# A change to a kernel

A Trainium2 kernel in raw Bass. Each change is traced through the code before it is run; then its result is given, and at the end why.

## The inputs

From the reference program:

~~~python
D_MODEL = 1024
BATCH = 1
SEQ = 256
DEPTH = 2
GRID_W = 64
CTX_LEN = 256
DIFF_HEADS = D_MODEL // 256
DIFF_QK_DIM = 64
DIFF_V_DIM = 2 * DIFF_QK_DIM
DIFF_WIDTH = DIFF_HEADS * DIFF_V_DIM
GLA_HEADS = D_MODEL // 256
GLA_DK = 64
GLA_DV = 128
GLA_WIDTH = GLA_HEADS * GLA_DV
GLA_GATE_RANK = 16
GLA_GATE_NORMALIZER = 16.0
GLA_CHUNK = 64
MIX_WIDTH = DIFF_WIDTH + GLA_WIDTH
Q_BLOCK = 128
ROPE_THETA = 10000.0
D_FF = 2816
N_EXPERTS = 8
TOP_K = 2
N_DENSE = (DEPTH + 1) // 2
N_MOE = DEPTH // 2
N_MOD = 6
EPS = 1e-6
IN_SIZES = (2 * DIFF_HEADS * DIFF_QK_DIM, 2 * DIFF_HEADS * DIFF_QK_DIM, DIFF_WIDTH, GLA_HEADS * GLA_DK, GLA_HEADS * GLA_DK, GLA_WIDTH, GLA_WIDTH, 2 * GLA_GATE_RANK)
IN_OFFSETS = tuple(int(o) for o in np.cumsum(IN_SIZES)[:-1])
N_IN = int(sum(IN_SIZES))
kernel_name = 'hybrid_diffattn_gla_moe_dit_block'
_drawn_inputs = setup_inputs
def setup_inputs(seed: int = 0) -> dict:
    key = jax.random.key(seed)
    ks = jax.random.split(key, 24)
    f32 = jnp.float32
    nrm = lambda k, shape, s: jax.random.normal(k, shape, f32) * s
    gain = lambda k, shape: 1.0 + 0.02 * jax.random.normal(k, shape, f32)
    return {
        'x': nrm(ks[0], (BATCH, SEQ, D_MODEL), 1.0),
        'c': nrm(ks[1], (BATCH, D_MODEL), 1.0),
        'ctx': nrm(ks[2], (BATCH, CTX_LEN, D_MODEL), 1.0),
        'c_ctx': nrm(ks[3], (D_MODEL,), 1.0),
        'w_mod': nrm(ks[4], (DEPTH, D_MODEL, N_MOD * D_MODEL), 0.5 * D_MODEL ** -0.5),
        'b_mod': nrm(ks[5], (DEPTH, N_MOD * D_MODEL), 0.02),
        'g_pre_mix': gain(ks[6], (DEPTH, D_MODEL)),
        'g_post_mix': gain(ks[7], (DEPTH, D_MODEL)),
        'g_pre_ffn': gain(ks[8], (DEPTH, D_MODEL)),
        'g_post_ffn': gain(ks[9], (DEPTH, D_MODEL)),
        'w_in': nrm(ks[10], (DEPTH, D_MODEL, N_IN), D_MODEL ** -0.5),
        'gla_gate_w2': nrm(ks[11], (DEPTH, 2, GLA_GATE_RANK, GLA_HEADS * GLA_DK), GLA_GATE_RANK ** -0.5),
        'gla_gate_b': nrm(ks[12], (DEPTH, 2, GLA_HEADS * GLA_DK), 0.1),
        'diff_lambda': nrm(ks[13], (DEPTH, 4, DIFF_QK_DIM), 0.1),
        'diff_subln': gain(ks[14], (DEPTH, DIFF_V_DIM)),
        'gla_onorm': gain(ks[15], (DEPTH, GLA_DV)),
        'w_out': nrm(ks[16], (DEPTH, MIX_WIDTH, D_MODEL), MIX_WIDTH ** -0.5),
        'ffn_w1': nrm(ks[17], (N_DENSE, D_MODEL, D_FF), D_MODEL ** -0.5),
        'ffn_w3': nrm(ks[18], (N_DENSE, D_MODEL, D_FF), D_MODEL ** -0.5),
        'ffn_w2': nrm(ks[19], (N_DENSE, D_FF, D_MODEL), D_FF ** -0.5),
        'router': nrm(ks[20], (N_MOE, D_MODEL, N_EXPERTS), D_MODEL ** -0.5),
        'moe_w1': nrm(ks[21], (N_MOE, N_EXPERTS, D_MODEL, D_FF), D_MODEL ** -0.5),
        'moe_w3': nrm(ks[22], (N_MOE, N_EXPERTS, D_MODEL, D_FF), D_MODEL ** -0.5),
        'moe_w2': nrm(ks[23], (N_MOE, N_EXPERTS, D_FF, D_MODEL), D_FF ** -0.5),
    }
def setup_inputs(seed=0):
    import zlib
    import numpy as np
    out = dict(_drawn_inputs(seed))
    spreads = {}
    factors = {'g_pre_mix': 3.208,
     'g_post_mix': 4.336,
     'g_post_ffn': 5.976,
     'diff_lambda': 2.978,
     'diff_subln': 4.358,
     'gla_onorm': 3.93}
    for name, (base, spread) in spreads.items():
        noise = np.random.default_rng([zlib.crc32(name.encode()), seed]).standard_normal(out[name].shape)
        drawn = base * np.exp(spread * noise) if base else spread * noise
        out[name] = __import__('jax').numpy.asarray(drawn.astype(out[name].dtype))
    for name, factor in factors.items():
        out[name] = (out[name] * factor).astype(out[name].dtype)
    return out
~~~

## The kernel

This version passes the check below. Parts that the changes do not touch are left out, as marked.

~~~python
from contextlib import ExitStack
import concourse.bass as bass
from concourse import mybir
F32 = mybir.dt.float32
F32R = mybir.dt.float32r
I32 = mybir.dt.int32
ACT = mybir.ActivationFunctionType
ALU = mybir.AluOpType
X_AXIS = mybir.AxisListType.X
P = 128
D_MODEL, CTX, LAT, DEPTH = 1024, 256, 256, 2
T = CTX + LAT
TILES = T // P
KT = D_MODEL // P
# ... lines 15 to 27 left out
RING = 3
# ... lines 29 to 31 left out
OUT_UNITS = D_MODEL // 256
# ... lines 33 to 37 left out
STAGE_UNITS = {"mod_a": MOD_A, "in": IN_F + IN_K, "mod_b": MOD_UNITS - MOD_A, "out": OUT_UNITS,
               "up": UP_UNITS, "down": DOWN_UNITS, "moe": EXPERTS * EXPERT_UNITS}
def unit_numbers():
    at, n = {}, 0
    for stage in STAGES:
# ... lines 43 to 45 left out
U, N_UNITS = unit_numbers()
C_IDENT, C_TRI, C_UPPER, C_ONES, C_PERM, C_IOTA = 0, 128, 384, 512, 640, 768
C_SELC, C_EPS, C_DESC, N_CONST = 1024, 1026, 1027, 1040
# ... lines 49 to 52 left out
def token_tiles(l, stage):
    return range(TILES) if l == 0 or stage == "mix" else range(CTX // P, TILES)
def mod_unit(l, j):
    return U["mod_a", l] + j if j < MOD_A else U["mod_b", l] + j - MOD_A
def mod_steps(units):
    steps = [[("mod",) + u] + ([("modx",) + units[n - 1]] if n else []) for n, u in enumerate(units)]
    return steps + [[("modx",) + units[-1]]]
def beside(l, stage):
# ... lines 61 to 65 left out
    return {n * step: here for n, here in enumerate(mod_steps(units))}
def sides(l):
# ... lines 68 to 72 left out
def expert_steps():
    steps, m = [], 0
    for c in range(FC + 2):
# ... lines 76 to 79 left out
        if c >= 2:
            here["down"] = m
# ... lines 82 to 87 left out
def attn_items(l):
    return [(h, t) for t in token_tiles(l, "out") for h in range(HEADS)]
def gla_items(l):
    return [(h, t) for t in token_tiles(l, "out") for h in range(HEADS)]
def psum_jobs():
    out = []
    for l in range(DEPTH):
        if l == 0:
            out += [key for here in mod_steps([(0, j) for j in range(MOD_A)]) for key in here]
        out += [("T", l, "mix", k) for k in range(KT)]
# ... lines 98 to 105 left out
        for i in range(n + 2):
            if i < n:
                out += [("S", l, i, 0), ("S", l, i, 1)]
            out += beside(l, "att").get(2 * i, [])
# ... lines 110 to 113 left out
            out += beside(l, "att").get(2 * i + 1, [])
# ... lines 115 to 118 left out
        for i in range(m + 1):
            if i < m:
                out.append(("M", l, i))
            out += beside(l, "gla").get(2 * i, [])
            if i >= 1:
                out.append(("OG", l, i - 1))
        out += [("GB", l, 0, s, h) for s in sides(l) for h in range(2)]
        out += [("MT", l, f) for f in range(KT)]
        out += [("Y", l, u, g) for u in range(OUT_UNITS) for g in range(2 if l == 0 else 1)]
        out += [("GB", l, 1, s, h) for s in sides(l) for h in range(2)]
        out += [("T", l, "ffn", k) for k in range(KT)]
# ... lines 130 to 135 left out
    return {key: n for n, key in enumerate(out)}
# ... lines 137 to 140 left out
A_X = 18432
A_ACTT = 22528
A_GATE = 30720
A_V, A_GV, A_GG, A_GQ, A_GK = 34816, 36864, 38912, 40960, 41984
A_GL, A_GT, A_OD, A_GLRT = 43008, 45056, 47104, 49152
A_CONST = 49664
# ... lines 147 to 153 left out
def release_points():
    at = {}
    for l in range(DEPTH):
        for j in range(MOD_UNITS):
            at[mod_unit(l, j)] = ("job", JOBS["mod", l, j])
        for u in range(IN_F):
            at[U["in", l] + u] = ("job", JOBS["F", l, 2 * u + 1])
        for u in range(IN_K):
            at[U["in", l] + IN_F + u] = ("job", JOBS["K", l, u, 1])
        for u in range(OUT_UNITS):
            at[U["out", l] + u] = ("job", JOBS["Y", l, u, 1 if l == 0 else 0])
    for j in range(UP_UNITS):
        at[U["up", 0] + j] = ("job", JOBS["GU", 0, j, 1])
    for i in range(DOWN_UNITS):
        at[U["down", 0] + i] = ("tile", 2 * i + 1) if i < DOWN_UNITS - 1 else ("job", JOBS["D", 0, TILES - 1, 1])
    return at
RELEASE = release_points()
PASSES = ((0, 0), (0, 1), (1, 0))
HALVES = (slice(0, UNIT // 2), slice(UNIT // 2, UNIT))
def n_keys(t):
    return CTX if t < CTX // P else T
# ... lines 175 to 179 left out
def build(nc, ctx, units, x_in, ctx_in, const_in, cols_in, wsm_in, gw2_in, lam_in, rope_in, out):
# ... lines 181 to 193 left out
    X = at("X", A_X, [P, TILES, D_MODEL])
    act_hi = at("act_hi", A_ACTT, [P, KT, T], F32R)
    act_lo = at("act_lo", A_ACTT + 4096, [P, KT, T], F32R)
    gexp = at("gexp", A_ACTT, [P, 4, 4, T])
    y_ffn = at("y_ffn", A_ACTT, [P, TILES, D_MODEL])
    gate = at("gate", A_GATE, [P, 2, 2, D_MODEL])
    qT = at("qT", A_GATE, [P, HEADS, T])
    kT = at("kT", A_GATE + 2048, [P, HEADS, T])
# ... lines 202 to 208 left out
    gqT = at("gqT", A_GQ, [P, 2, T])
    gkT = at("gkT", A_GK, [P, 2, T])
    gl = at("gl", A_GL, [P, TILES, T])
    zabs = at("zabs", A_GT, [P, TILES, T])
    GT = at("GT", A_GT, [P, 4, T])
    klT = at("klT", A_GL, [P, 4, TILES, P])
    gla_junk = at("gla_junk", A_GT, [P, P])
    probs = at("probs", A_GL, [P, 2, 2, T])
    probsT = at("probsT", A_GL + 2048, [P, 2, T])
    att_junk = at("att_junk", A_GL + 3072, [P, P])
    rope = at("rope", A_GL + 3584, [P, 2, LAT])
    hf = at("hf", A_GL, [P, RING, T])
# ... lines 221 to 228 left out
    glrT = at("glrT", A_GLRT, [33, T])
    const = at("const", A_CONST, [P, N_CONST])
    cols = at("cols", A_COLS, [P, N_COLS])
    wsm = at("wsm", A_WSM, [P, 576])
    gw2 = at("gw2", A_GW2, [33, T])
    Am = at("Am", A_AM, [P, 2, 2, P])
    ffnT = at("ffnT", A_AT, [P, FT, T])
    ffn_hi = at("ffn_hi", A_ATS, [P, 2, T], F32R)
    ffn_lo = at("ffn_lo", A_ATS + 1024, [P, 2, T], F32R)
    ffn_sil = at("ffn_sil", A_SIL, [P, 2, T])
# ... lines 239 to 254 left out
    ssq, std, rstd = stat("ssq", 4), stat("std", 4), stat("rstd", 4)
# ... lines 256 to 264 left out
    row_max, neg_max, row_sum, row_inv = (at(n, stat_at[0] + 8 * i, [P, 2, 2]) for i, n in
                                          enumerate(("row_max", "neg_max", "row_sum", "row_inv")))
    stat_at[0] += 32
    neg_lam, lam_sum, lam_exp = stat("neg_lam", 2), stat("lam_sum", 4), stat("lam_exp", 4)
# ... lines 269 to 275 left out
    ident, ones = const[:, C_IDENT:C_IDENT + P], const[:, C_ONES:C_ONES + P]
    tri = const[:, C_TRI:C_TRI + 2 * P]
    eps = const[:, C_EPS:C_EPS + 1]
    sems = {}
    def sem(name):
# ... lines 281 to 288 stand in the diff
    emptied = [sem(f"emptied{b}") for b in range(BANKS)]
    def bank(key):
        return psum[:, JOBS[key] % BANKS, :]
    def wait_filled(eng, key):
        eng.wait_ge(filled, JOBS[key] + 1)
    def wait_copied(eng, key):
        eng.wait_ge(emptied[JOBS[key] % BANKS], JOBS[key] // BANKS + 1)
# ... lines 296 to 298 left out
    def wait_released(eng, n):
        kind, count = RELEASE[n]
        eng.wait_ge(filled if kind == "job" else sem("down_tiles"), count + 1)
    def esem(name, tau):
        return sem(f"e_{name}{tau}")
    def wait_expert_unit_used(eng, e, m):
        before = m < 0
        m %= EXPERT_UNITS
        for c, here in enumerate(STEPS):
            for name, unit, chunk in (("half", here.get("up", (-1,))[0], c), ("up", here.get("up", (-1,))[-1], c),
                                      ("down", here.get("down", -1), c - 2)):
# ... lines 310 to 321 left out
    weights, acts = (w_hi, w_lo), (act_hi, act_lo)
    y_mix_of, y_ffn_of, y_moe_of = (lambda t: y_mix[:, t, :]), (lambda t: y_ffn[:, t, :]), (lambda t: y_moe[:, t - 2, :])
    block = ctx.enter_context(nc.Block())
    @block.sync
    def _(sp):
# ... lines 327 to 337 left out
            load(n % RING, min(n, N_UNITS - 1))
        sp.wait_ge(sem("x_ffn1"), 2)
        sp.dma_start(out[0].rearrange("(t p) d -> p t d", p=P), X[:, CTX // P:TILES, :]).then_inc(stored, 16)
# ... lines 341 to 346 stand in the diff
        pool.wait_ge(sem("zeros"), 2)
        for l in range(DEPTH):
            if l == 1:
                pool.wait_ge(filled, JOBS["T", 1, "mix", 0] + 1)
            pool.dma_start(rope[:, :, :], rope_in).then_inc(rope_loaded, 16)
# ... lines 352 to 357 stand in the diff
        def split_upto(n):
            while split[0] <= min(n, U["moe", 1] - 1):
                i = split[0]
                act.wait_ge(arrived[i % RING], 16 * (i // RING + 1))
                if i >= RING:
                    wait_released(act, i - RING)
                for part in HALVES:
                    act.activation(w_hi[:, i % RING, part], raw[:, i % RING, part], ACT.Copy).then_inc(hi_ready, 1)
                split[0] += 1
        def copy_out(key, dst, src, scale=1.0):
# ... lines 368 to 374 stand in the diff
        act.dma_start(wsm[:, :], wsm_in).then_inc(loaded, 16)
# ... lines 376 to 381 stand in the diff
            act.activation(c_cols[:, :, 2 * i], c_act[:, 8 * i:8 * i + 8], ACT.Copy).then_inc(sem("c_hi"), 1)
        def mod_step(kind, l, j):
            if kind == "mod":
                split_upto(mod_unit(l, j) + 2)
                if (l, j) != (0, 0):
                    wait_filled(act, ("modx", l, j - 1) if j else ("modx", l - 1, MOD_UNITS - 1))
                copy_out(("mod", l, j), mod_row[:, :], bank(("mod", l, j))[0:4, 0:256])
        def beside_item(l, stage, place):
            for key in beside(l, stage).get(place, ()):
                mod_step(*key)
        def gates_on_all(l, w):
            for s in sides(l):
# ... lines 394 to 412 stand in the diff
            w = 0 if stage == "mix" else 1
            act.wait_ge(sem(f"scale{l}"), 4 * (w + 1))
            for k in range(KT):
                key = ("T", l, stage, k)
                wait_filled(act, key)
                sides = halves(l, stage)
                if k >= RING and len(sides) == 2:
                    act.wait_ge(sem(f"act_lo_{stage}{l}"), k - RING + 1)
                for s in sides:
                    dst = h2T[:, k, :] if len(sides) == 1 else hf[:, k % RING, s * 256:(s + 1) * 256]
# ... lines 423 to 431 stand in the diff
            for t in range(TILES):
                wait_filled(act, ("Z", l, t))
                act.activation(zabs[:, t, :], bank(("Z", l, t)), ACT.Abs).then_inc(sem(f"zabs{l}"), 1)
            for t in range(TILES):
                act.wait_ge(sem(f"zabs{l}"), t + 1)
                act.activation(zabs[:, t, :], zabs[:, t, :], ACT.Exp, scale=-1.0).then_inc(done, 1)
            act.wait_ge(done, TILES)
            for t in range(TILES):
                act.activation(zabs[:, t, :], zabs[:, t, :], ACT.Ln, bias=const[:, C_ONES:C_ONES + 1]).then_inc(done, 1)
        def gate_exps(l, dp):
            done = sem(f"gexp{l}")
            act.wait_ge(sem(f"gsub{l}"), 2 * dp + 2)
            act.activation(gexp[:, 1, dp, :], gexp[:, 0, dp, :], ACT.Exp, scale=-1.0).then_inc(done, 1)
            act.activation(gexp[:, 2, dp, :], gexp[:, 2, dp, :], ACT.Exp).then_inc(done, 1)
# ... lines 446 to 451 stand in the diff
                split_upto(U["in", l] + u + 2)
                for f in (2 * u, 2 * u + 1):
                    dst = (qT[:, f, :] if f < 4 else kT[:, f - 4, :] if f < 8 else
# ... lines 455 to 457 left out
            for u in range(IN_K):
                split_upto(U["in", l] + IN_F + u + 2)
# ... lines 460 to 469 left out
            for dp in range(4):
                wait_copied(act, ("G", l, dp))
                act.activation(gexp[:, 3, dp, :], GT[:, dp, :], ACT.Exp).then_inc(sem(f"gexp{l}"), 1)
        def attention(l):
            items = attn_items(l)
            n = len(items)
            for i in range(n + 2):
                if i < n:
# ... lines 478 to 481 left out
                    for j in range(2):
                        act.activation(probs[:, b, j, 0:keys], bank(("S", l, i, j))[:, 0:keys], ACT.Exp,
# ... lines 484 to 497 left out
                if i >= 2:
                    key, (h, t) = ("O", l, i - 2), items[i - 2]
                    wait_filled(act, key)
                    act.activation(od[:, t, h * P:(h + 1) * P], bank(key)[:, 0:P], ACT.Copy)
# ... lines 502 to 507 left out
        def head_std(l, dst, src, last):
            t0 = 4 * token_tiles(l, "out")[0]
            wait_copied(act, last)
            act.activation(dst[:, t0:16], src[:, t0:16], ACT.Sqrt, bias=eps, scale=1.0 / VD).then_inc(sem(f"head_std{l}"), 1)
        def gla(l):
            for dp in range(4):
                copy_out(("KT", l, dp), klT[:, dp, :, :].rearrange("p t n -> p (t n)"), bank(("KT", l, dp)))
            t0 = token_tiles(l, "out")[0]
            act.activation(gg[:, t0:TILES, :], gg[:, t0:TILES, :], ACT.Silu).then_inc(sem(f"gg_silu{l}"), 1)
            for i, (h, t) in enumerate(gla_items(l)):
# ... lines 518 to 520 left out
                act.activation(og[:, t, h * P:(h + 1) * P], bank(key)[:, 0:P], ACT.Copy)
# ... lines 522 to 526 left out
        def merged(l):
            lo = token_tiles(l, "out")[0] * P
            for f in range(KT):
                key = ("MT", l, f)
                wait_filled(act, key)
                if f >= RING:
                    act.wait_ge(sem(f"act_lo_out{l}"), f - RING + 1)
# ... lines 534 to 541 stand in the diff
                for g in range(2 if l == 0 else 1):
                    key, t = ("Y", l, u, g), 2 * g if l == 0 else 2
                    copy_out(key, y_mix[:, t:t + 2, u * 256:(u + 1) * 256], bank(key).rearrange("p (t n) -> p t n", t=2))
            act.wait_ge(sem(f"act_lo_out{l}"), KT)
            mean_square("post", l, "mix", token_tiles(l, "out"), y_mix_of, lambda t: y_junk[:, :],
                        lambda n: wait_copied(act, key))
            gates_on_all(l, 1)
        def dense_ffn():
            for j in range(UP_UNITS):
                split_upto(U["up", 0] + j + 2)
                key = ("GU", 0, j, 0)
                wait_filled(act, key)
                if j >= 2:
# ... lines 555 to 561 stand in the diff
                    act.wait_ge(sem("down_tiles"), f - 1)
                act.activation(ffn_hi[:, f % 2, :], ffnT[:, f, :], ACT.Copy).then_inc(sem("ffn_hi"), 1)
            for t in range(TILES):
                for h in range(2):
                    key = ("D", 0, t, h)
                    copy_out(key, y_ffn[:, t, h * 512:(h + 1) * 512], bank(key))
            mean_square("post", 0, "ffn", range(TILES), y_ffn_of, lambda t: y_junk[:, :], lambda n: wait_copied(act, key))
        for l in range(DEPTH):
            if l == 0:
# ... lines 571 to 580 stand in the diff
            in_projection(l)
            attention(l)
            head_std(l, od_std, od_ssq, ("O", l, len(attn_items(l)) - 1))
            gla(l)
# ... lines 585 to 587 left out
            norm(l, "ffn")
            modulated(l, "ffn")
            if l == 0:
                dense_ffn()
        for q in range(4):
            key = ("H2", q)
            wait_filled(act, key)
            act.activation(h2_hi[:, q // 2, (q % 2) * 512:(q % 2 + 1) * 512], bank(key), ACT.Copy).then_inc(sem("h2_hi"), 1)
        act.wait_ge(sem("top_gap"), 1)
        act.activation(rt[:, 4:6], rt[:, 4:6], ACT.Exp).then_inc(sem("top_exp"), 1)
        wait_copied(act, ("POS",))
        def split_expert(e, start, stop):
            for m in range(start, stop):
                n = U["moe", 1] + m
                act.wait_ge(arrived[n % RING], e * (16 * EXPERT_UNITS // RING) + 16 * (n // RING + 1))
                wait_expert_unit_used(act, e, m - RING)
                for part in HALVES:
                    act.activation(w_hi[:, n % RING, part], raw[:, n % RING, part], ACT.Copy).then_inc(hi_ready, 1)
        def gathered(e, tau):
            for b in range(2):
                act.wait_ge(esem("gather", tau), e * 4 + (b + 1))
                act.activation(xt_hi[:, 4 * b:4 * b + 4, tau, :], psum[:, b, :].rearrange("p (k n) -> p k n", n=P),
                               ACT.Copy).then_inc(esem("xt_hi", tau), 1)
# ... lines 611 to 613 left out
        with act.Fori(0, EXPERTS) as e:
# ... lines 615 to 621 left out
            def copy_selT(tau):
                act.wait_ge(esem("selT", tau), e + 1)
                act.activation(selT[:, tau, :, :], psum[:, TURN_BANK, 0:256].rearrange("p (t n) -> p t n", t=2),
                               ACT.Copy).then_inc(esem("selT_copy", tau), 1)
            def turned(c, tau):
                act.wait_ge(esem("turn", tau), e * FC + (c + 1))
                if c >= 2:
                    act.wait_ge(esem("down", tau), (e + 1) * FC + (c - 1))
                act.activation(eT_hi[:, tau, c % 2, :], psum[:, TURN_BANK, 0:256], ACT.Copy).then_inc(esem("eT_hi", tau), 1)
            def output(tau):
                act.wait_ge(esem("down", tau), (e + 2) * FC)
                if tau:
                    act.wait_ge(esem("scatter", 0), (e + 1) * 4)
                for h in range(2):
                    act.activation(ey_hi[:, h * 512:(h + 1) * 512], psum[:, 4 + 2 * tau + h, :], ACT.Copy).then_inc(
# ... lines 637 to 654 left out
        mean_square("post", 1, "ffn", (2, 3), y_moe_of, lambda t: y_junk[:, :], lambda n: None)
    @block.vector
    def _(dve):
        steps = [0]
        def link(ins):
            steps[0] += 1
            ins.then_inc(sem("dve_step"), 1)
            dve.wait_ge(sem("dve_step"), steps[0])
        split = [0]
        def split_upto(n):
            while split[0] <= min(n, U["moe", 1] - 1):
                i = split[0]
                for half, part in enumerate(HALVES):
                    dve.wait_ge(hi_ready, 2 * i + half + 1)
                    ins = dve.tensor_tensor(w_lo[:, i % RING, part], raw[:, i % RING, part],
                                            w_hi[:, i % RING, part].bitcast(F32), ALU.subtract)
                ins.then_inc(lo_ready, 1)
                split[0] += 1
# ... lines 673 to 679 stand in the diff
            dve.wait_ge(sem("lam_exp"), 1)
            for l in range(DEPTH):
                dve.scalar_tensor_tensor(neg_lam[:, l:l + 1], lam_exp[:, 2 * l + 1:2 * l + 2], LAM_INIT[l],
                                         lam_exp[:, 2 * l:2 * l + 1], ALU.subtract, ALU.subtract)
                ins = dve.tensor_scalar(sub_gain[:, l:l + 1], cols[:, V_LAYER + l * V_STRIDE + V_SUB:][:, 0:1],
                                        1.0 - LAM_INIT[l], None, ALU.mult)
            ins.then_inc(sem("lam_ready"), 1)
        dve.wait_ge(sem("c_hi"), 2)
# ... lines 688 to 696 stand in the diff
            dst = modc[:, l, field, k:k + 2, :]
            two_sides = lambda at: cols[:, base + at:][:, 0:2].unsqueeze(2).to_broadcast([P, 2, 2])
            empties(dve.tensor_tensor(dst, bank(key)[:, 0:4].rearrange("p (k s) -> p k s", k=2), two_sides(V_BMOD + 2 * j),
                                      ALU.add), key)
            w, part = divmod(field, 3)
            if part:
                wait_copied(dve, key)
            if part == 1:
                dve.scalar_tensor_tensor(dst, dst, 1.0, two_sides((V_GPM, V_GPF)[w] + k), ALU.add,
                                         ALU.mult).then_inc(sem(f"scale{l}"), 1)
            elif part == 2:
# ... lines 708 to 723 stand in the diff
        def in_projection(l):
            dve.wait_ge(sem(f"glr_hi{l}"), 1)
            dve.tensor_tensor(glr_lo[:, :, :], wsm[:, l * 256:(l + 1) * 256].rearrange("p (k n) -> p k n", n=32),
                              glr_hi[:, :, :].bitcast(F32), ALU.subtract).then_inc(sem(f"glr_lo{l}"), 1)
            split_upto(U["in", l] + IN_F + 1)
# ... lines 729 to 732 left out
            split_upto(U["in", l] + IN_F + 2)
# ... lines 734 to 741 left out
            split_upto(U["mod_b", l] + 1)
            wait_filled(dve, ("K", l, IN_K - 1, 1))
            for dp in range(4):
# ... lines 745 to 747 left out
                at_chunk = lambda i: g[:, :, i:i + 1].to_broadcast([P, T // CHUNK, CHUNK])
# ... lines 749 to 751 left out
        def gate_products(l, dp):
            d, pair = divmod(dp, 2)
            dve.wait_ge(sem(f"gexp{l}"), 4 + 3 * (dp + 1))
            link(dve.tensor_copy(decay[:, dp, :], by_chunk(gexp[:, 3, dp, :])[:, :, LAST_OF[d]]))
            for kind, other in ((2, gkT), (0, gqT), (1, gkT), (3, gqT)):
                dve.tensor_tensor(gexp[:, kind, dp, :], gexp[:, kind, dp, :], other[:, pair, :],
                                  ALU.mult).then_inc(sem(f"gmul{l}"), 1)
        def rotate(l):
            cos, sin = (rope[:, i:i + 1, :].to_broadcast([P, 2, LAT]) for i in range(2))
            dve.wait_ge(rope_loaded, 16 * (l + 1))
            for b in range(4):
                key = ("rope", l, b)
                dst = (qT if b < 2 else kT)[:, 2 * (b % 2):2 * (b % 2) + 2, CTX:T]
                wait_filled(dve, key)
                empties(dve.tensor_tensor(rope_tmp[:, :, :], bank(key).rearrange("p (h n) -> p h n", h=2), sin,
                                          ALU.mult), key)
                link(dve.tensor_tensor(dst, dst, cos, ALU.mult))
                wait_copied(dve, key)
                dve.tensor_tensor(dst, dst, rope_tmp[:, :, :], ALU.add).then_inc(sem(f"roped{l}"), 1)
                dve.wait_ge(sem(f"roped{l}"), b + 1)
        def attention(l):
            items = attn_items(l)
            n = len(items)
            for i in range(n + 1):
                if i >= 1:
# ... lines 777 to 779 left out
                    link(dve.reciprocal(row_inv[:, b, :], row_sum[:, b, :]))
                    link(dve.tensor_scalar(row_inv[:, b, 1:2], row_inv[:, b, 1:2], neg_lam[:, l:l + 1], None, ALU.mult))
                    link(dve.tensor_scalar(probs[:, b, 1, 0:keys], probs[:, b, 1, 0:keys], row_inv[:, b, 1:2], None,
                                           ALU.mult))
                    dve.scalar_tensor_tensor(probs[:, b, 0, 0:keys], probs[:, b, 0, 0:keys], row_inv[:, b, 0:1],
                                             probs[:, b, 1, 0:keys], ALU.mult, ALU.add).then_inc(sem(f"probs{l}"), 1)
                if i < n:
# ... lines 787 to 790 left out
                    link(ins)
                    dve.tensor_scalar(neg_max[:, b, :], row_max[:, b, :], -QK ** -0.5, None, ALU.mult).then_inc(
# ... lines 793 to 798 left out
        def heads_normed(l, dst, s, r, count):
            t0 = token_tiles(l, "out")[0]
            dve.wait_ge(sem(f"head_std{l}"), count)
            link(dve.reciprocal(r[:, 4 * t0:16], s[:, 4 * t0:16]))
            part = dst[:, t0:TILES, :].rearrange("p t (h n) -> p (t h) n", n=P)
            dve.tensor_tensor(part, part, r[:, 4 * t0:16].unsqueeze(2).to_broadcast([P, 16 - 4 * t0, P]),
                              ALU.mult).then_inc(sem(f"merged{l}"), 1)
        def gla(l):
            for dp in range(4):
                order = chunk_order(dp // 2)
                for n in range(7):
# ... lines 810 to 816 left out
                    else:
                        ins = dve.scalar_tensor_tensor(states[:, dp, after, :], states[:, dp, here, :],
                                                       decay[:, dp, here:here + 1], ds, ALU.mult, ALU.add)
# ... lines 820 to 822 left out
                    else:
                        link(ins)
            for i, (h, t) in enumerate(gla_items(l)):
# ... lines 826 to 837 left out
            t0 = token_tiles(l, "out")[0]
            dve.wait_ge(sem(f"gg_silu{l}"), 1)
            wait_copied(dve, ("OG", l, len(gla_items(l)) - 1))
            link(dve.tensor_tensor(og[:, t0:TILES, :], og[:, t0:TILES, :], gg[:, t0:TILES, :], ALU.mult))
            heads_normed(l, og, og_std, og_rstd, 2)
        def residual(l, stage, y):
            tiles = token_tiles(l, "out")
            w = 0 if stage == "mix" else 1
            for s in sides(l):
                for h in range(2):
                    wait_copied(dve, ("GB", l, w, s, h))
# ... lines 849 to 857 stand in the diff
                wait_copied(dve, ("GU", 0, j, 0))
                key = ("GU", 0, j, 1)
# ... lines 860 to 866 stand in the diff
        for l in range(DEPTH):
            if l == 0:
# ... lines 869 to 877 stand in the diff
            in_projection(l)
# ... lines 879 to 885 stand in the diff
                low_parts(l, "ffn", 0)
                dense_ffn()
                residual(l, "ffn", y_ffn_of)
# ... lines 889 to 894 left out
        link(dve.memset(y_moe[:, :, :], 0.0))
        link(dve.memset(route[:, :, :, :], 0.0))
        link(dve.memset(counts_i[:, :], 0))
# ... lines 898 to 901 left out
        descending = const[:, C_DESC:C_DESC + EXPERTS].unsqueeze(1).to_broadcast([P, 2, EXPERTS])
        key = ("LG",)
# ... lines 904 to 906 left out
        for n, pick in enumerate((FIRST, SECOND)):
            link(dve.tensor_reduce(two(n), field(LOGIT), X_AXIS, ALU.max))
            link(dve.tensor_tensor(field(pick), field(LOGIT), wide(two(n)), ALU.is_equal))
            link(dve.tensor_tensor(field(pick), field(pick), descending, ALU.mult))
            link(dve.tensor_reduce(two(3), field(pick), X_AXIS, ALU.max))
            link(dve.tensor_tensor(field(pick), field(pick), wide(two(3)), ALU.is_equal))
            if n == 0:
                link(dve.scalar_tensor_tensor(field(LOGIT), field(FIRST), -3.0e38, field(LOGIT), ALU.mult, ALU.add))
        dve.tensor_tensor(two(2), two(1), two(0), ALU.subtract).then_inc(sem("top_gap"), 1)
        dve.tensor_tensor(field(TAKEN), field(FIRST), field(SECOND), ALU.add).then_inc(sem("taken"), 1)
        dve.wait_ge(sem("top_exp"), 1)
        link(dve.tensor_scalar(two(4), two(2), 1.0, None, ALU.add))
        link(dve.reciprocal(two(4), two(4)))
        link(dve.tensor_tensor(two(5), two(4), two(2), ALU.mult))
        link(dve.tensor_tensor(field(FIRST), field(FIRST), wide(two(4)), ALU.mult))
        link(dve.tensor_tensor(field(SECOND), field(SECOND), wide(two(5)), ALU.mult))
        link(dve.tensor_tensor(field(WEIGHT), field(FIRST), field(SECOND), ALU.add))
        key = ("POS",)
# ... lines 925 to 930 left out
        def select(e):
# ... lines 932 to 934 left out
            for tt in range(2):
                dve.tensor_scalar(sel[:, tt, :], const[:, C_IOTA:C_IOTA + 2 * P], e_cols[:, 2 * tt + 1:2 * tt + 2],
                                  e_cols[:, 2 * tt:2 * tt + 1], ALU.is_equal, ALU.mult).then_inc(sem("sel"), 1)
        def split_expert(e, start, stop):
            for m in range(start, stop):
                n = U["moe", 1] + m
                for half, part in enumerate(HALVES):
# ... lines 942 to 954 left out
        with dve.Fori(0, EXPERTS) as e:
            many = dve.value_load(counts_i[0:1, bass.ds(e, 1)], min_val=0, max_val=LAT) > P
            many_next = dve.value_load(counts_i[0:1, bass.ds(e + 1, 1)], min_val=0, max_val=LAT) > P
            def product(c, tau):
# ... lines 959 to 961 left out
                dve.tensor_tensor(e_act[:, tau, c % 2, :], e_sil[:, tau, :], psum[:, up_bank(c, tau), 256:512],
                                  ALU.mult).then_inc(esem("act", tau), 1)
# ... lines 964 to 973 left out
            def added(tau):
                for n in range(4):
# ... lines 976 to 979 left out
                    dve.scalar_tensor_tensor(y_moe[:, tt, part], psum[:, scatter_bank(n, tau), :],
                                             e_weight[:, tt:tt + 1], y_moe[:, tt, part], ALU.mult,
                                             ALU.add).then_inc(esem("added", tau), 1)
# ... lines 983 to 1014 left out
        residual(1, "ffn", y_moe_of)
    @block.tensor
    def _(pe):
        def three(dst, lhs, rhs, first, last):
            for n, (a, b) in enumerate(PASSES):
# ... lines 1020 to 1024 left out
        def mod_step(kind, l, j):
            key = (kind, l, j)
            if kind == "mod":
                s = unit(mod_unit(l, j))
                wait_emptied(pe, key)
                for k in range(KT):
                    for part_of in range(2):
                        ins = pe.matmul(bank(key)[0:4, 0:256], c_cols[:, k, :], weights[part_of][:, s, k * 256:(k + 1) * 256],
                                        start=k == 0 and part_of == 0, stop=k == KT - 1 and part_of == 1)
            else:
                wait_copied(pe, ("mod", l, j))
                wait_emptied(pe, key)
                for i in range(2):
                    ins = pe.matmul(bank(key)[:, 2 * i:2 * i + 2], mod_row[:, i * P:(i + 1) * P],
                                    const[0:4, C_SELC:C_SELC + 2], start=True, stop=True)
            ins.then_inc(filled, 1)
        def beside_item(l, stage, place):
            for key in beside(l, stage).get(place, ()):
                mod_step(*key)
        def gates_on_all(l, w):
            pe.wait_ge(sem(f"gate_cols{l}"), 4 * (w + 1))
            for s in sides(l):
# ... lines 1047 to 1053 left out
        def turn(l, stage):
            tiles = token_tiles(l, stage)
            pe.wait_ge(sem(f"xn_{stage}{l}"), len(tiles))
            for k in range(KT):
                key = ("T", l, stage, k)
                wait_emptied(pe, key)
                for t in tiles:
                    ins = pe.transpose(bank(key)[:, t * P:(t + 1) * P], xn[:, t, k * P:(k + 1) * P], ident)
                ins.then_inc(filled, 1)
        def gate_logits(l):
            wait_copied(pe, ("glrT", l))
            pe.wait_ge(gw2_loaded, 16 * (l + 1))
# ... lines 1066 to 1070 left out
        def gate_sums(l):
            pe.wait_ge(sem(f"gl{l}"), TILES)
            for dp in range(4):
                key, d = ("G", l, dp), dp // 2
                wait_emptied(pe, key)
                for t in range(TILES):
                    ins = pe.matmul(bank(key)[:, t * P:(t + 1) * P], gl[:, t, dp * P:(dp + 1) * P],
                                    const[:, C_TRI + d * P:C_TRI + (d + 1) * P], start=True, stop=True)
                ins.then_inc(filled, 1)
        def in_projection(l):
            for u in range(IN_F):
                s = unit(U["in", l] + u)
# ... lines 1083 to 1105 left out
            for u in range(IN_K):
                s = unit(U["in", l] + IN_F + u)
# ... lines 1108 to 1120 left out
        def rotate(l):
            for b in range(4):
                key = ("rope", l, b)
                src = qT if b < 2 else kT
                wait_emptied(pe, key)
                for i in range(2):
                    h = 2 * (b % 2) + i
                    wait_copied(pe, ("F", l, h + (0 if b < 2 else 4)))
                    ins = pe.matmul(bank(key)[:, i * 256:(i + 1) * 256], const[:, C_PERM:C_PERM + P], src[:, h, CTX:T],
                                    start=True, stop=True)
                ins.then_inc(filled, 1)
        def attention(l):
# ... lines 1133 to 1138 left out
            for i in range(n + 2):
# ... lines 1140 to 1156 left out
                if i >= 2:
# ... lines 1158 to 1160 left out
                    tiles = n_keys(t) // P
                    for k in range(tiles):
                        ins = pe.matmul(bank(key)[:, 0:P], probsT[:, i % 2, k * P:(k + 1) * P], v[:, k, h * P:(h + 1) * P],
                                        start=k == 0, stop=k == tiles - 1)
                    ins.then_inc(filled, 1)
                beside_item(l, "att", 2 * i + 1)
        def gla(l):
# ... lines 1168 to 1193 left out
            for i in range(len(items) + 1):
# ... lines 1195 to 1205 left out
                if i >= 1:
# ... lines 1207 to 1220 left out
                    for n, (half, d) in enumerate(parts):
# ... lines 1222 to 1226 left out
        def out_projection(l):
            tiles = token_tiles(l, "out")
            pe.wait_ge(sem(f"merged{l}"), 2)
            for f in range(KT):
                key = ("MT", l, f)
                src = od if f < 4 else og
                wait_emptied(pe, key)
                for t in tiles:
                    ins = pe.transpose(bank(key)[:, t * P:(t + 1) * P], src[:, t, (f % 4) * P:(f % 4 + 1) * P], ident)
                ins.then_inc(filled, 1)
            for u in range(OUT_UNITS):
                s = unit(U["out", l] + u)
# ... lines 1239 to 1248 left out
        def dense_ffn():
            for j in range(UP_UNITS):
                s = unit(U["up", 0] + j)
# ... lines 1252 to 1263 left out
            for f in range(FT):
                s = unit(U["down", 0] + f // 2)
# ... lines 1266 to 1274 left out
                    ins.then_inc(sem("down_tiles"), 1)
        pe.wait_ge(sem("c_lo"), 2)
        for l in range(DEPTH):
# ... lines 1278 to 1284 stand in the diff
            in_projection(l)
            attention(l)
            gla(l)
# ... lines 1288 to 1290 left out
            turn(l, "ffn")
            if l == 0:
                dense_ffn()
        for q in range(4):
            key, tt = ("H2", q), q // 2
            wait_emptied(pe, key)
            for k in range(4):
                kk = 4 * (q % 2) + k
                wait_copied(pe, ("T", 1, "ffn", kk))
                ins = pe.transpose(bank(key)[:, k * P:(k + 1) * P], h2T[:, kk, tt * P:(tt + 1) * P], ident)
            ins.then_inc(filled, 1)
        key = ("LG",)
# ... lines 1303 to 1308 left out
        key = ("POS",)
        pe.wait_ge(sem("taken"), 1)
        wait_emptied(pe, key)
        upper = const[:, C_UPPER:C_UPPER + P]
        for field_at, parts in ((0, ((upper, 0),)), (1, ((ones, 0), (upper, 1))), (2, ((ones, 0), (ones, 1)))):
            for n, (lhs, tt) in enumerate(parts):
# ... lines 1315 to 1318 left out
        for tau in range(2):
            for name in ("half", "up", "down"):
# ... lines 1321 to 1343 left out
        with pe.Fori(0, EXPERTS) as e:
            many = pe.value_load(counts_i[0:1, bass.ds(e, 1)], min_val=0, max_val=LAT) > P
            many_next = pe.value_load(counts_i[0:1, bass.ds(e + 1, 1)], min_val=0, max_val=LAT) > P
            def eunit(m):
                n = U["moe", 1] + m
# ... lines 1349 to 1389 left out
            def down(c, s, tau):
# ... lines 1391 to 1397 left out
                ins.then_inc(esem("down", tau), 1)
            def scatter(tau):
# ... lines 1400 to 1404 left out
                for n in range(4):
# ... lines 1406 to 1409 left out
                    for i, src in enumerate((ey_hi, ey_lo)):
                        ins = pe.matmul(psum[:, scatter_bank(n, tau), :], selT[:, tau, tt, :], src[:, h * 512:(h + 1) * 512],
                                        start=i == 0, stop=i == 1)
                    ins.then_inc(esem("scatter", tau), 1)
            for c in range(FC + 2):
# ... lines 1415 to 1423 left out
                if "down" in here:
                    s = eunit(here["down"])
                    both(pe, many, lambda tau: down(c - 2, s, tau), [("down", 1)])
# ... lines 1427 to 1458 left out
def pack(inputs):
# ... lines 1460 to 1470 left out
    for stage, l in STAGES:
        if stage in ("mod_a", "mod_b"):
# ... lines 1473 to 1477 left out
        elif stage == "out":
            for u in range(OUT_UNITS):
# ... lines 1480 to 1483 left out
        elif stage == "down":
# ... lines 1485 to 1499 left out
    col = lambda x: x.reshape(-1, P).T
    cols[:, V_C:V_C + 8], cols[:, V_CC:V_CC + 8] = col(a["c"][0]), col(a["c_ctx"])
    wsm = np.zeros((P, 576), np.float32)
    gw2 = np.zeros((DEPTH, 33, T), np.float32)
    for l in range(DEPTH):
# ... lines 1505 to 1512 left out
        for i, g in enumerate(("g_post_mix", "g_post_ffn")):
            cols[:, b + V_POST + 8 * i:b + V_POST + 8 * (i + 1)] = col(a[g][l])
    wsm[:, 512:] = a["router"][0].reshape(KT, P, EXPERTS).transpose(1, 0, 2).reshape(P, 64)
    return {
        "units": units, "x_in": np.ascontiguousarray(a["x"][0]), "ctx_in": np.ascontiguousarray(a["ctx"][0]),
        "const_in": constants(), "cols_in": cols, "wsm_in": wsm, "gw2_in": gw2,
# ... lines 1519 to 1531 left out
~~~

## The check

Each version is built for the chip and then run in the instruction-level simulator with its race detector on. The run must end, and the outputs must be finite and agree with the reference within bounds. A version can fail by a data race, a semaphore race, a deadlock, NaN or inf, wrong values, a read of memory that it has not written, or a refusal by the build. The simulator fills memory that was never written with NaN and refuses most reads of bytes that still belong to an earlier tile.

## Change 1, to the kernel above

~~~diff
--- before.py
+++ after.py
@@ -281,8 +281,8 @@
         if name not in sems:
             sems[name] = nc.alloc_semaphore(name)
         return sems[name]
-    loaded, cols_loaded, x_loaded, rope_loaded, gw2_loaded, stored = (
-        sem(n) for n in ("loaded", "cols_loaded", "x_loaded", "rope_loaded", "gw2_loaded", "stored"))
+    loaded, cols_loaded, const_loaded, x_loaded, rope_loaded, gw2_loaded, stored = (
+        sem(n) for n in ("loaded", "cols_loaded", "const_loaded", "x_loaded", "rope_loaded", "gw2_loaded", "stored"))
     arrived = [sem(f"arrived{s}") for s in range(RING)]
     hi_ready, lo_ready, units_used = sem("hi_ready"), sem("lo_ready"), sem("units_used")
     filled = sem("filled")
@@ -341,6 +341,10 @@
         sp.wait_ge(stored, 16)
     @block.gpsimd
     def _(pool):
+        def add(l, stage, y):
+            for n, t in enumerate(token_tiles(l, "out")):
+                pool.wait_ge(sem(f"y_{stage}{l}"), n + 1)
+                pool.tensor_tensor(X[:, t, :], X[:, t, :], y(t), ALU.add).then_inc(sem(f"x_{stage}{l}"), 1)
         pool.memset(Am[:, :, :, :], 0.0).then_inc(sem("zeros"), 1)
         pool.wait_ge(sem("zeros"), 1)
         pool.memset(glrT[32:33, :], 1.0).then_inc(sem("zeros"), 1)
@@ -352,6 +356,10 @@
             if l == 1:
                 pool.wait_ge(filled, JOBS["Z", 0, TILES - 1] + 1)
             pool.dma_start(gw2[:, :], gw2_in[l]).then_inc(gw2_loaded, 16)
+            add(l, "mix", y_mix_of)
+            if l == 0:
+                add(0, "ffn", y_ffn_of)
+        add(1, "ffn", y_moe_of)
     @block.scalar
     def _(act):
         split = [0]
@@ -368,7 +376,7 @@
             wait_filled(act, key)
             act.activation(dst, src, ACT.Copy, scale=scale).then_inc(emptied[JOBS[key] % BANKS], 1)
         act.dma_start(cols[:, :], cols_in).then_inc(cols_loaded, 16)
-        act.dma_start(const[:, :], const_in).then_inc(loaded, 16)
+        act.dma_start(const[:, :], const_in).then_inc(const_loaded, 16)
         for i, src in enumerate((ctx_in, x_in)):
             act.dma_start(X[:, 2 * i:2 * i + 2, :],
                           src.rearrange("(t p) d -> p t d", p=P)).then_inc(x_loaded, 16)
@@ -376,6 +384,7 @@
         act.dma_start(lam_in_sb[:, :, :, :, :].rearrange("p a b c d -> p (a b c d)"),
                       lam_in.to_broadcast([P, DEPTH * 4 * QK])).then_inc(loaded, 16)
         act.wait_ge(cols_loaded, 16)
+        act.wait_ge(const_loaded, 16)
         act.activation(c_act[:, :], cols[:, 0:16], ACT.Silu).then_inc(sem("c_act"), 1)
         act.wait_ge(sem("c_act"), 1)
         for i in range(2):
@@ -394,19 +403,21 @@
                 for h in range(2):
                     key = ("GB", l, w, s, h)
                     copy_out(key, gate[:, w, s, h * 512:(h + 1) * 512], bank(key))
-        def mean_square(name, l, stage, tiles, src, junk, wait):
+        def mean_square(name, l, stage, tiles, src, junk, wait, some=None):
             done = sem(f"{name}_{stage}{l}")
             for n, t in enumerate(tiles):
+                if some is not None and n not in some:
+                    continue
                 wait(n)
                 act.activation(junk(t), src(t), ACT.Square, accum_out=ssq[:, t:t + 1]).then_inc(done, 1)
                 act.wait_ge(done, 2 * n + 1)
                 act.activation(std[:, t:t + 1], ssq[:, t:t + 1], ACT.Sqrt, bias=eps, scale=1.0 / D_MODEL).then_inc(done, 1)
-        def norm(l, stage):
+        def norm(l, stage, some=None):
             tiles = token_tiles(l, stage)
             source = {("mix", 0): x_loaded, ("mix", 1): sem("x_ffn0"), ("ffn", 0): sem("x_mix0"),
                       ("ffn", 1): sem("x_mix1")}[stage, l]
             mean_square("norm", l, stage, tiles, lambda t: X[:, t, :], lambda t: xn[:, t, :],
-                        lambda n: act.wait_ge(source, (16 * (n // 2 + 1)) if (stage, l) == ("mix", 0) else n + 1))
+                        lambda n: act.wait_ge(source, 16 * (n // 2 + 1) if (stage, l) == ("mix", 0) else n + 1), some)
         def halves(l, stage):
             return (0, 1) if l == 0 or stage == "mix" else (1,)
         def modulated(l, stage):
@@ -423,9 +434,6 @@
                     ins = act.activation(dst, bank(key)[:, s * 256:(s + 1) * 256], ACT.Identity,
                                          scale=modc[:, l, 3 * w + 1, k, s:s + 1], bias=modc[:, l, 3 * w, k, s:s + 1])
                 ins.then_inc(emptied[JOBS[key] % BANKS], 1)
-                if len(sides) == 2:
-                    wait_copied(act, key)
-                    act.activation(act_hi[:, k, :], hf[:, k % RING, :], ACT.Copy).then_inc(sem(f"act_hi_{stage}{l}"), 1)
         def gate_logs(l):
             done = sem(f"gate_log{l}")
             act.wait_ge(sem(f"roped{l}"), 4)
@@ -446,6 +454,7 @@
             act.wait_ge(done, 4 + 3 * dp + 1)
             act.activation(gexp[:, 0, dp, :], gexp[:, 0, dp, :], ACT.Exp).then_inc(done, 1)
         def in_projection(l):
+            act.wait_ge(loaded, 32)
             act.activation(glr_hi[:, :, :], wsm[:, l * 256:(l + 1) * 256].rearrange("p (k n) -> p k n", n=32),
                            ACT.Copy).then_inc(sem(f"glr_hi{l}"), 1)
             for u in range(IN_F):
@@ -534,8 +543,6 @@
                 gain = sub_gain[:, l:l + 1] if f < 4 else cols[:, V_LAYER + l * V_STRIDE + V_ON:][:, 0:1]
                 act.activation(hf[:, f % RING, lo:T], bank(key)[:, lo:T], ACT.Copy, scale=gain).then_inc(
                     emptied[JOBS[key] % BANKS], 1)
-                wait_copied(act, key)
-                act.activation(act_hi[:, f, lo:T], hf[:, f % RING, lo:T], ACT.Copy).then_inc(sem(f"act_hi_out{l}"), 1)
         def out_projection(l):
             for u in range(OUT_UNITS):
                 split_upto(U["out", l] + u + 2)
@@ -555,7 +562,7 @@
                     wait_copied(act, ("GU", 0, j - 2, 1))
                 act.activation(ffn_sil[:, j % 2, :], bank(key), ACT.Silu).then_inc(emptied[JOBS[key] % BANKS], 1)
             for f in range(FT):
-                split_upto(U["down", 0] + f // 2 + 1)
+                split_upto(U["down", 0] + (f + 1) // 2 + 1)
                 if f == 0:
                     wait_copied(act, ("GU", 0, FT - 1, 1))
                 if f >= 2:
@@ -571,10 +578,10 @@
                 for n, here in enumerate(mod_steps([(0, j) for j in range(MOD_A)])):
                     for key in here:
                         mod_step(*key)
-                    if n == 2:
-                        norm(0, "mix")
-                        act.wait_ge(sem("lam_sum"), 1)
-                        act.activation(lam_exp[:, :], lam_sum[:, :], ACT.Exp).then_inc(sem("lam_exp"), 1)
+                    if 2 <= n < 2 + TILES:
+                        norm(0, "mix", (n - 2,))
+                act.wait_ge(sem("lam_sum"), 1)
+                act.activation(lam_exp[:, :], lam_sum[:, :], ACT.Exp).then_inc(sem("lam_exp"), 1)
             else:
                 norm(l, "mix")
             modulated(l, "mix")
@@ -673,7 +680,7 @@
         def empties(ins, key):
             ins.then_inc(emptied[JOBS[key] % BANKS], 1)
         def lambdas():
-            dve.wait_ge(loaded, 48)
+            dve.wait_ge(loaded, 32)
             link(dve.tensor_tensor(lam_prod[:, :, :, :], lam_in_sb[:, :, :, 0, :], lam_in_sb[:, :, :, 1, :], ALU.mult))
             dve.tensor_reduce(lam_sum[:, :], lam_prod[:, :, :, :].rearrange("p a b d -> p (a b) d"), X_AXIS,
                               ALU.add).then_inc(sem("lam_sum"), 1)
@@ -688,9 +695,9 @@
         for i in range(2):
             dve.tensor_tensor(c_cols[:, :, 2 * i + 1], c_act[:, 8 * i:8 * i + 8],
                               c_cols[:, :, 2 * i].bitcast(F32), ALU.subtract).then_inc(sem("c_lo"), 1)
-        def mod_step(kind, l, j):
+        def mod_step(kind, l, j, ahead=2):
             if kind == "mod":
-                split_upto(mod_unit(l, j) + 2)
+                split_upto(mod_unit(l, j) + ahead)
                 return
             key, base, field, k = ("modx", l, j), V_LAYER + l * V_STRIDE, j // 4, 2 * (j % 4)
             wait_filled(dve, key)
@@ -708,16 +715,20 @@
                 dve.tensor_tensor(dst, dst, two_sides(V_POST + 8 * w + k), ALU.mult).then_inc(sem(f"gate_cols{l}"), 1)
         def beside_item(l, stage, place):
             for key in beside(l, stage).get(place, ()):
-                mod_step(*key)
-        def norm(l, stage):
+                mod_step(*key, ahead=1)
+        def norm(l, stage, some=None):
             tiles = token_tiles(l, stage)
             for n, t in enumerate(tiles):
+                if some is not None and n not in some:
+                    continue
                 dve.wait_ge(sem(f"norm_{stage}{l}"), 2 * n + 2)
                 link(dve.reciprocal(rstd[:, t:t + 1], std[:, t:t + 1]))
                 dve.tensor_scalar(xn[:, t, :], X[:, t, :], rstd[:, t:t + 1], None, ALU.mult).then_inc(
                     sem(f"xn_{stage}{l}"), 1)
         def low_parts(l, stage, lo):
             for k in range(KT):
+                wait_copied(dve, ("MT", l, k) if stage == "out" else ("T", l, stage, k))
+                dve.tensor_copy(act_hi[:, k, lo:T], hf[:, k % RING, lo:T]).then_inc(sem(f"act_hi_{stage}{l}"), 1)
                 dve.wait_ge(sem(f"act_hi_{stage}{l}"), k + 1)
                 dve.tensor_tensor(act_lo[:, k, lo:T], hf[:, k % RING, lo:T], act_hi[:, k, lo:T].bitcast(F32),
                                   ALU.subtract).then_inc(sem(f"act_lo_{stage}{l}"), 1)
@@ -849,9 +860,8 @@
             for n, t in enumerate(tiles):
                 dve.wait_ge(sem(f"post_{stage}{l}"), 2 * n + 2)
                 link(dve.reciprocal(rstd[:, t:t + 1], std[:, t:t + 1]))
-                link(dve.scalar_tensor_tensor(y(t), y(t), rstd[:, t:t + 1],
-                                              gate[:, w, 0 if t < 2 else 1, :], ALU.mult, ALU.mult))
-                dve.tensor_tensor(X[:, t, :], X[:, t, :], y(t), ALU.add).then_inc(sem(f"x_{stage}{l}"), 1)
+                dve.scalar_tensor_tensor(y(t), y(t), rstd[:, t:t + 1], gate[:, w, 0 if t < 2 else 1, :], ALU.mult,
+                                         ALU.mult).then_inc(sem(f"y_{stage}{l}"), 1)
         def dense_ffn():
             for j in range(UP_UNITS):
                 split_upto(U["up", 0] + j + 2)
@@ -860,7 +870,7 @@
                 wait_filled(dve, key)
                 empties(dve.tensor_tensor(ffnT[:, j, :], ffn_sil[:, j % 2, :], bank(key), ALU.mult), key)
             for f in range(FT):
-                split_upto(U["down", 0] + f // 2 + 1)
+                split_upto(U["down", 0] + (f + 1) // 2 + 1)
                 dve.wait_ge(sem("ffn_hi"), f + 1)
                 dve.tensor_tensor(ffn_lo[:, f % 2, :], ffnT[:, f, :], ffn_hi[:, f % 2, :].bitcast(F32),
                                   ALU.subtract).then_inc(sem("ffn_lo"), 1)
@@ -869,9 +879,9 @@
                 for n, here in enumerate(mod_steps([(0, j) for j in range(MOD_A)])):
                     for key in here:
                         mod_step(*key)
-                    if n == 2:
-                        norm(0, "mix")
-                        lambdas()
+                    if 2 <= n < 2 + TILES:
+                        norm(0, "mix", (n - 2,))
+                lambdas()
             else:
                 norm(l, "mix")
             low_parts(l, "mix", 0)
@@ -879,7 +889,7 @@
             attention(l)
             gla(l)
             low_parts(l, "out", token_tiles(l, "out")[0] * P)
-            split_upto(U["out", l] + OUT_UNITS - 1)
+            split_upto(U["out", l] + OUT_UNITS + 1)
             residual(l, "mix", y_mix_of)
             norm(l, "ffn")
             if l == 0:
@@ -1278,7 +1288,7 @@
             if l == 0:
                 for n, here in enumerate(mod_steps([(0, j) for j in range(MOD_A)])):
                     if n == 1:
-                        pe.wait_ge(loaded, 48)
+                        pe.wait_ge(const_loaded, 16)
                     for key in here:
                         mod_step(*key)
             turn(l, "mix")
~~~

### Trace

1. The hunks, in order.
- New semaphore `const_loaded`.
- GpSimd gains `add`: waits `y_{stage}{l}`, adds `y(t)` into `X`, increments `x_{stage}{l}`.
- `add` is called for mix 0, ffn 0, mix 1, ffn 1, after each layer's `rope` and `gw2` DMAs.
- The `const` DMA moves from `loaded` to `const_loaded`; ScalarE waits `const_loaded >= 16` before `c_act`.
- ScalarE `mean_square` and `norm` gain `some`. The `x_loaded` threshold stays `16 * (n // 2 + 1)`.
- The ScalarE `act_hi` copy leaves `modulated`.
- ScalarE `in_projection` gains `wait_ge(loaded, 32)`.
- The ScalarE `act_hi` copy leaves `merged`.
- ScalarE down loop splits up to `(f + 1) // 2 + 1`.
- ScalarE first norm: one tile per step at n = 2 to 5; `lam_exp` after the loop.
- `lambdas` waits `loaded >= 32`.
- VectorE `mod_step` gains `ahead`, 1 from `beside_item`; `norm` gains `some`.
- `low_parts` gains `wait_copied` and the `act_hi` copy.
- `residual` increments `y_*` and drops the add.
- VectorE down split, first norm and `lambdas` mirror ScalarE; the split after `low_parts(l, "out")` goes two units further.
- TensorE waits `const_loaded >= 16` at n = 1.

2. Does `loaded` still count right? Its printed incrementers were `const`, `wsm` and `lam_in_sb`, 48 in all, matching the old waits. Two remain, so 32 is the full count for `lambdas` and for the `wsm` read into `glr_hi`. `const_loaded` has one DMA, so 16 is full; ScalarE's `eps` reads and TensorE's `C_SELC` read at n = 1 follow such a wait. This closes.

3. Does `x_loaded >= 16` mean that tiles 0 and 1 have landed? Two DMAs go out back to back on ScalarE with no wait between: i = 0 writes `X[:, 0:2, :]`, i = 1 writes `X[:, 2:4, :]`, both `.then_inc(x_loaded, 16)`. Thresholds: n = 0, 1 wait 16; n = 2, 3 wait 32. The Trainium skill, page "DMA: Bandwidth & Descriptors", states that HWDGE completion is not FIFO per issuing engine, and that with two DMAs in flight on one semaphore the later one's engine increments can fill the count before the earlier has landed. So 16 can be met by a mixture of increments from both DMAs. Only 32 is unambiguous.

4. What ordered that wait before the change? Before, `norm(0, "mix")` ran at `n == 2`, after `mod_step("mod", 0, 0..2)`, each of which does `copy_out` with `wait_filled`. The `("mod", 0, 1)` job is issued on TensorE after `pe.wait_ge(loaded, 48)` at `n == 1`, that is after `const`, `wsm` and `lam_in_sb` completed. `wsm` and `lam_in_sb` are issued on the ScalarE queue after both `X` DMAs and span 128 partitions. The same page states that each engine's semaphore write lands only after every earlier write from that SDMA engine. So `loaded == 48` implied that both `X` DMAs and their increments had landed, and `x_loaded` stood at 32 before the wait for 16 was reached.

5. What orders it after the change? TensorE now waits only `const_loaded >= 16`, and `const` is issued before the `X` DMAs. ScalarE's path to `norm(0, "mix", (0,))` at n = 2 holds `cols_loaded`, `const_loaded`, `arrived`, `filled` and release waits. The weight DMAs come from SyncE, with no printed tie to the `X` loads. `act.wait_ge(loaded, 32)` stands in `in_projection`, after the norm. On VectorE `lambdas()` with its `loaded` wait also moved after the loop. So at n = 2 `act.wait_ge(x_loaded, 16)` is reached with both DMAs possibly in flight, and either DMA's increments can meet it. The Square then reads `X[:, 0, :]`. The cover of step 4 is removed: this is a wait that different increments can meet.

6. The spread norm counts: n = 2, 3, 4, 5 give tiles 0 to 3. ScalarE waits `done >= 2n + 1` (1, 3, 5, 7), VectorE `2n + 2` (2, 4, 6, 8), `xn_mix0` reaches 4. `MOD_A` is not printed; the loop has `MOD_A + 1` steps, and `scale0 >= 4` needs field 1 (j = 4 to 7), so 8 units give n up to 8. VectorE at n waits only for what ScalarE issued at the same n. No cycle appears.

7. `low_parts`: `wait_copied(dve, ("T", l, stage, k))` is met by the last Identity writing `hf[:, k % RING]`. k = 0 slot 0; k = 3 slot 0, rewritten after `act_lo >= 1`; k = 7 slot 1 after `act_lo >= 5`. The `act_lo` op follows the wait on `act_hi >= k + 1`, so the copy has finished too. `act_hi` aliases `gexp` and `y_ffn`. For mix 1, job `("T", 1, "mix", 0)` follows `xn_mix1 >= 4`, which follows `x_ffn0 >= 4`, so GpSimd's reads of `y_ffn` are complete. For "out", `MT` follows `merged >= 2`, after the last `OG`. TensorE's waits on the hi and lo parts are in lines left out. Whether a VectorE copy may write float32r, the Trainium skill does not say; VectorE already writes float32r `act_lo` and `w_lo`.

8. GpSimd order. `X`, `y_mix`, `y_ffn`, `y_moe` are SBUF, legal for GpSimd. Sequence: rope 0, gw2 0, add mix 0, add ffn 0, wait for `T(1, mix, 0)`, rope 1, wait for `Z(0, TILES - 1)`, gw2 1, add mix 1, add ffn 1. `T(1, mix, 0)` needs `x_ffn0`, produced earlier in that queue. Each `X[:, t]` add follows `y >= n + 1`, which VectorE raises after its own reads of that tile. Layer 1 counts to 2, matching `sp.wait_ge(sem("x_ffn1"), 2)`. Successive adds to one tile are chained through norm and `y`. The queue is consistent.

9. Split depth. Down loop on ScalarE: f = 1 splits D+2, needing D-1, job `("GU", 0, last, 1)`, fine. f = 3 splits D+3, needing `down_tiles >= 2`, tiles 0 and 1, whose `ffn_hi` was issued earlier. f = 5 needs tiles to 3. No cycle. VectorE's split to `U["out"] + 5` is matched by ScalarE at u = 3, which needs `Y` of u = 2, whose low part VectorE made earlier in the same call. With `ahead=1`, unit m is split by its own mod step at the latest. These hold.

10. Weighing. Steps 2 and 6 to 9 close on printed lines. Steps 3 to 5 do not: the half-count wait on `x_loaded` lost the ordering that `loaded >= 48` gave through TensorE, and it is reached at n = 2 of layer 0, before every other changed access. It rests on how far the detector credited that ordering. A race report on `X[:, 0, :]` is second, a float32r refusal or a pass less likely. The forecast is a semaphore race.

Verdict before the run: it fails with a semaphore race (chance of passing: 42 in 100).

### Result

The version failed with a semaphore race.

~~~text
SemaphoreRace: Activation (I-268) waits for semaphore $103 x_loaded >= 16, which can be met by Activation (I-232) (incremented it to 16) and also by Activation (I-233) (incremented it to 32): on hardware the wait may pass after either.
~~~

## Trying a fix

Steps 3 to 5 found this: I-232 and I-233 are likely the two `X` loads on ScalarE, and the wait for `x_loaded >= 16` is the one at tiles 0 and 1 of `norm(0, "mix")`. Only the full count of 32 is unambiguous; waiting for it needs no new semaphore or queue order.

~~~diff
--- before.py
+++ after.py
@@ -418,5 +418,5 @@
                       ("ffn", 1): sem("x_mix1")}[stage, l]
             mean_square("norm", l, stage, tiles, lambda t: X[:, t, :], lambda t: xn[:, t, :],
-                        lambda n: act.wait_ge(source, 16 * (n // 2 + 1) if (stage, l) == ("mix", 0) else n + 1), some)
+                        lambda n: act.wait_ge(source, 32 if (stage, l) == ("mix", 0) else n + 1), some)
         def halves(l, stage):
             return (0, 1) if l == 0 or stage == "mix" else (1,)
~~~

Two DMAs add 16 each, so 32 is the complete sum and no partial mixture can meet it. Both are issued before the wait and neither depends on the norm, so no deadlock arises. VectorE reads `X` only after `norm_mix0`, which follows the wait. The spread norm and the GpSimd adds stay as they are. The risk is a second fault hidden behind this one, such as in the float32r copies or the split depths, whose partners are partly left out. Chance of passing: 80 in 100.

The patched version passed the check.

The pass confirms that waiting for 32 removes the reported fault; the patched version was not run on a chip. It is a cure that orders more than needed: tiles 0 and 1 read only what the `ctx_in` load writes, yet now also wait for the `x_in` load, so that overlap is given up. The change's other hunks stand, none of them tested alone.

## Why change 1 failed

The rule is in the message and in the Trainium skill, "DMA: Bandwidth & Descriptors": a partial count shared by DMAs in flight names neither. Likely protection before the change: `pe.wait_ge(loaded, 48)`, through `wsm`, queued behind both loads; the one DMA that `const_loaded` counts is issued before them. Restoring that wait alone was not run. A chip is exposed too: the page reports stale partitions measured on trn2 in this pattern.

The trace in hindsight. Step 3 found the ambiguous wait; step 5 decided it by showing the lost cover. Step 4's account of the old protection fits the code, but no run isolates it.

Step 10 is false in "before every other changed access": TensorE's `C_SELC` read under the new `const_loaded` wait comes at n = 1, before n = 2. The counts of steps 2, 6 and 7 recount correctly. Step 6's "VectorE at n waits only for what ScalarE issued at the same n" is too narrow: VectorE's `mod_step` also does `wait_filled(dve, key)` on TensorE's `modx` jobs.

Left-out lines: step 6 guessed `MOD_A` as 8; step 7 called `w_lo` float32r, a dtype not printed. Step 10's "Steps 2 and 6 to 9 close on printed lines" is therefore false: step 6 rests on the unprinted `MOD_A`, step 7 itself leaves TensorE's waits on the hi and lo parts to lines left out, and step 9 takes the units just before `U["down", 0]` to be the up units, while the order in `STAGES` is not printed.

The patched version keeps VectorE's copy into `act_hi`, the GpSimd adds and the deeper splits, and it builds and passes the simulator. The race feared on `X[:, 0, :]` is the same fault, and the full count removes it.

To carry over. When a change moves a DMA to a new semaphore or weakens a startup wait, list every wait for less than the full count on a semaphore shared by several DMAs, and check whether the old wait was what put it behind all of them. Where no other wait puts the waiter behind all of them, DMAs that can be in flight together need their own semaphores if they are awaited separately; on a shared one, wait for the full count of all that can be in flight. An increment left uncounted is safe if it is ordered after the wait or after the increments that the wait counted.
